# A change to a kernel

A Trainium2 kernel in raw Bass. Each change is traced through the code before it is run; then its result is given, and at the end why.

## The inputs

From the reference program:

~~~python
D_MODEL = 1024
BATCH = 1
SEQ = 1024
DEPTH = 1
DEC_BATCH = 1
DEC_SEQ = 64
PAST_LEN = 256
CHUNK = 64
N_META = 16
D_CONV = D_MODEL // 2
CONV_WIDTH = 3
RET_HEADS = 4
RET_HEAD_DIM = 128
D_RET = RET_HEADS * RET_HEAD_DIM
D_MIX = D_CONV + D_RET
D_FF = 4 * D_MODEL
ROPE_BASE = 10000.0
NORM_EPS = 1e-6
GN_EPS = 1e-5
D_IN = 3 * D_CONV + 4 * D_RET
IN_SPLITS = (D_CONV, 2 * D_CONV, 3 * D_CONV, 3 * D_CONV + D_RET, 3 * D_CONV + 2 * D_RET, 3 * D_CONV + 3 * D_RET)
kernel_name = "hymba_shortconv_retnet_stream_step"
_drawn_inputs = setup_inputs
def setup_inputs(seed: int = 0) -> dict:
    key = jax.random.key(seed)
    ks = jax.random.split(key, 14)
    f32 = jnp.float32
    return {
        "x_prompt": jax.random.normal(ks[0], (BATCH, SEQ, D_MODEL), f32),
        "x_sample": jax.random.normal(ks[1], (DEC_BATCH, DEC_SEQ, D_MODEL), f32),
        "state_conv": jax.random.normal(ks[2], (DEPTH, DEC_BATCH, CONV_WIDTH - 1, D_CONV), f32),
        "state_ret": 0.5 * jax.random.normal(ks[3], (DEPTH, DEC_BATCH, RET_HEADS, RET_HEAD_DIM, RET_HEAD_DIM), f32),
        "meta_tokens": jax.random.normal(ks[4], (N_META, D_MODEL), f32),
        "norm_mix_w": 1.0 + 0.02 * jax.random.normal(ks[5], (DEPTH, D_MODEL), f32),
        "w_in": jax.random.normal(ks[6], (DEPTH, D_MODEL, D_IN), f32) * D_MODEL ** -0.5,
        "conv_w": jax.random.normal(ks[7], (DEPTH, CONV_WIDTH, D_CONV), f32) * CONV_WIDTH ** -0.5,
        "ret_gn_w": 1.0 + 0.02 * jax.random.normal(ks[8], (DEPTH, D_RET), f32),
        "w_out": jax.random.normal(ks[9], (DEPTH, D_MIX, D_MODEL), f32) * D_MIX ** -0.5,
        "norm_ffn_w": 1.0 + 0.02 * jax.random.normal(ks[10], (DEPTH, D_MODEL), f32),
        "w_up": jax.random.normal(ks[11], (DEPTH, D_MODEL, D_FF), f32) * D_MODEL ** -0.5,
        "w_down": jax.random.normal(ks[12], (DEPTH, D_FF, D_MODEL), f32) * D_FF ** -0.5,
        "norm_final_w": 1.0 + 0.02 * jax.random.normal(ks[13], (D_MODEL,), f32),
    }
def setup_inputs(seed=0):
    import zlib
    import numpy as np
    out = dict(_drawn_inputs(seed))
    spreads = {}
    factors = {'ret_gn_w': 21.857, 'norm_ffn_w': 10.561, 'norm_final_w': 20.413, 'state_conv': 5.04}
    for name, (base, spread) in spreads.items():
        noise = np.random.default_rng([zlib.crc32(name.encode()), seed]).standard_normal(out[name].shape)
        drawn = base * np.exp(spread * noise) if base else spread * noise
        out[name] = __import__('jax').numpy.asarray(drawn.astype(out[name].dtype))
    for name, factor in factors.items():
        out[name] = (out[name] * factor).astype(out[name].dtype)
    return out
~~~

## The kernel

This version passes the check below. Parts that the changes do not touch are left out, as marked.

~~~python
from contextlib import ExitStack
import numpy as np
import concourse.bass as bass
from concourse import mybir
F32 = mybir.dt.float32
F32R = mybir.dt.float32r
ALU = mybir.AluOpType
ACT = mybir.ActivationFunctionType
P = 128
D = 1024
SEQ = 1024
SAMPLE = 64
# ... lines 13 to 16 left out
HD = 128
# ... lines 18 to 21 left out
KT = D // P
TX = META + SEQ + SAMPLE
# ... lines 24 to 27 left out
XTILES = (TX + P - 1) // P
META_AT = [META - 2, META - 1, *range(META - 2)]
SB = 384
# ... lines 31 to 41 left out
IN_BANK = {"D0": D0_BANK, "D1": D1_BANK, "P1": C21_BANK, "P6": C21_BANK, "P7": C21_BANK, "P4": C21_BANK, "P2": C11_BANK,
           "P5": C12_BANK, "P3": C12_BANK}
IN_OPENS = ["P1", "P2", "P5"]
IN_TAPS = ["P1", "P6", "P5"]
IN_SUMS = ["C11", "C22", "C12"]
I_RAW = ["A11", "A12", "A21", "A22"]
I_SUM = ["S3", "S1", "S2", "S4"]
I_HI = ["A11", "A12", "A21", "A22", "S3", "S1", "S2", "S4"]
I_LO = ["A11", "A12", "A21", "A22", "S2", "S1", "S3", "S4"]
EV_DVE = ["k.D0", "k.C11", "q.D1", "q.C22", "q.C21", "k.C12", "c.D0", "c.C11", "c.C12", "b.C21", "b.C22", "b.D1"]
EV_ACT = ["g.D0", "g.C11", "xt.D1", "xt.C22", "g.C12", "xt.C21"]
# ... lines 53 to 59 stand in the diff
BY_ACT = ["kC", "kA", "kB"]
BY_DVE = [s for s in STEPS if s not in BY_ACT]
KORDER = [0, 1, 2, 4, 5, 6, 7, 3]
# ... lines 63 to 68 left out
OPS = 7
P1, P2, P6, P5, P7, P4, P3 = range(OPS)
# ... lines 71 to 78 left out
W_RAW = {"A11": (0, 0), "A12": (0, 1), "A21": (1, 0), "A22": (1, 1)}
# ... lines 80 to 100 left out
H_OF = {P1: (0, 0), P2: (0, 0), P6: (0, 1), P3: (0, 1), P4: (1, 0), P5: (1, 1), P7: (1, 1)}
# ... lines 102 to 113 left out
def constants():
    half = HD // 2
# ... lines 116 to 134 left out
def build(nc, x_prompt, x_sample, state_conv, state_ret, meta_tokens, norm_mix_w, w_in, conv_w, ret_gn_w,
# ... lines 136 to 138 left out
    with ctx:
# ... lines 140 to 145 left out
        def sb(name, shape, at, dt=F32):
            return nc.alloc_sbuf_tensor_at(name, shape, dt, offset=at)
        xt_dram = nc.dram_tensor("xt_parts", [4, P, 4, SB], F32, kind="Internal").ap()
        tx_dram = nc.dram_tensor("tx_parts", [4, P, 4, SB], F32, kind="Internal").ap()
        r1 = region(36864 + 28672 + 2 * SLOTS * 2048)
        hn_hi = sb("hn_hi", [P, KT, TX], r1, F32R)
        hn_lo = sb("hn_lo", [P, KT, TX], r1 + 36864, F32R)
# ... lines 153 to 155 left out
        r_ih = r1 + 36864 + KT * TX * 4
# ... lines 157 to 180 left out
        y_more = sb("y_more", [P, 2, D], r_fl + 5 * 2048)
        y_first = [sb("y_first0", [P, D], r_do + P5 * 2048), sb("y_first1", [P, D], r_do + OPS * 2048 + P5 * 2048)]
        assert P7 == P5 + 1
        i_hi = {name: sb(f"i_hi_{name}", [P, 512], r_ih + 2048 * n, F32R) for n, name in enumerate(I_HI)}
        i_low = {name: r_il + 2048 * n for n, name in enumerate(["A11", "A12", "A21", "A22", "S3", "S4"])}
# ... lines 186 to 190 left out
        xr = sb("xr", [P, 4, D], r_mid + HEADS * TY * 4)
        wv_hi = sb("wv_hi", [P, KT, 512], r2, F32R)
# ... lines 193 to 198 stand in the diff
        mid = sb("mid", [P, KT, TY], r_mid)
        mid_hi = sb("mid_hi", [P, KT, TP], r2, F32R)
# ... lines 201 to 212 left out
        cw = sb("cw", [P, 3], region(12))
        hist = sb("hist", [P, 2], region(8))
# ... lines 215 to 220 stand in the diff
        r3 = place["at"]
        u = sb("u", [P, TX + 2], region((TX + 2) * 4))
        junk = sb("junk", [P, D], r3)
        cos_t = sb("cos_t", [P, TX], region(TX * 4))
        sin_t = sb("sin_t", [P, TX], region(TX * 4))
        qT = sb("qT", [P, SEQ + P], region((SEQ + P) * 4))
        kT = sb("kT", [P, SEQ + P], region((SEQ + P) * 4))
# ... lines 228 to 242 left out
        i_lo["A11"] = i_hi["S2"]
        i_lo["A12"] = i_hi["S4"]
# ... lines 245 to 251 stand in the diff
        pp = [ctx.enter_context(nc.psum_tensor(f"pp{n}", [P, 1024], F32)) for n in range(4)]
        ps = [pp[n // 2][:, n % 2 * 512:n % 2 * 512 + 512] for n in range(8)]
        def T1(t):
            return (1, 4) if t == 2 else [(2, 5), (6, 7)][t % 2]
        RET = [6, 7]
        def sem(name):
            return ctx.enter_context(nc.semaphore(name))
        eps_ready = sem("eps_ready")
# ... lines 260 to 265 stand in the diff
        v_done = sem("v_done")
        v_taken = sem("v_taken")
# ... lines 268 to 270 left out
        rope_in = sem("rope_in")
# ... lines 272 to 275 left out
        xt_done = sem("xt_done")
        hn_hi_ready = sem("hn_hi_ready")
        hn_ready = sem("hn_ready")
# ... lines 279 to 287 left out
        in_sum = sem("in_sum")
        ev_dve = sem("ev_dve")
# ... lines 290 to 296 stand in the diff
        ret_done = sem("ret_done")
        ret_act = sem("ret_act")
# ... lines 299 to 413 left out
        def tx_part(name, low):
            if name in tx_hi:
                return (tx_lo if low else tx_hi)[name][:, :, :]
            half, col = {"B11": (0, 0), "B21": (1, 0), "T1": (0, SB), "B22": (1, SB)}[name]
# ... lines 418 to 440 left out
        def h_part(p, q):
            second, nh = H_OF[p]
# ... lines 443 to 455 left out
        def x_part(name, k, low):
            if name in XT:
                return (xt_lo if low else xt_hi)[:, XT[name], k, :]
            half, col = {"B11": (0, 0), "B21": (1, 0), "T1": (0, SB), "B22": (1, SB)}[name]
# ... lines 460 to 466 left out
        LOW, HIGH = slice(0, 512), slice(512, 1024)
# ... lines 468 to 472 left out
        def _(sp):
            def load_x(t):
                if t >= 4:
                    sp.wait_ge(xt_done, 2 * (t - 3))
                for src, at, n in x_rows(X_ORDER[t]):
                    sp.dma_start(xr[at:at + n, t % 4, :], src).then_inc(x_in[t % 4], 16)
            def load_in(i, r, name, more=0):
                off = i * P + (UNITS[2 * r + (name[1] == "2")][1] + more)
                half = 4 * (name[2] == "2")
                sp.dma_start(i_raw[name][:, :].rearrange("p (k c) -> p k c", k=4),
                             w_in_t[:, half:half + 4, bass.ds(off, P)]).then_inc(iw_in[name], 16)
# ... lines 484 to 498 left out
                sp.wait_ge(ret_dve, 1 + i * len(BY_DVE) + n_dve("UC"))
                sp.dma_start(new_ret_sample[0, 0, bass.ds(i, 1), :, :].rearrange("a p c -> p (a c)"), s_new[:, :]).then_inc(s_new_out, 16)
# ... lines 501 to 508 stand in the diff
            for k in range(3, KT):
                load_wv(k)
            load_x(2)
            load_x(3)
            for name in ("A11", "A12", "A21", "A22"):
# ... lines 514 to 528 stand in the diff
            load_tx("T1")
            sp.wait_ge(v_done, XTILES)
            load_tx("T2")
            load_tx("T3")
            load_tx("T4")
            def load_out(m):
                k, nh = KORDER[m // 2], m % 2
                sp.dma_start(raw[m % 4], w_out_t[:, k, nh * 512:nh * 512 + 512]).then_inc(raw_in[m % 4], 16)
            def run(i, r):
                sp.wait_ge(in_sum, summed(i, r, "C11"))
                load_next(i, r, "A11")
                sp.wait_ge(iw_sum, n_part(I_SUM, i, r, "S4"))
                load_next(i, r, "A12")
                sp.wait_ge(blk_done, blk(i, r, "D1"))
# ... lines 543 to 546 left out
                sp.wait_ge(blk_done, blk(i, r, "P4"))
# ... lines 548 to 571 left out
            sp.dma_start(normw[:, :], norm_ffn_w[0:1, :].broadcast_to([P, D])).then_inc(normw_in, 16)
# ... lines 573 to 581 left out
            def load_w(g, name, at):
                a, half = W_RAW[name]
                sp.dma_start(fo_raw[:, at, :].rearrange("p (k c) -> p k c", k=4),
                             w_up_t[:, 4 * half:4 * half + 4, bass.ds((g * 2 + a) * P, P)]).then_inc(ww_in[name], 16)
# ... lines 586 to 607 left out
            def next_loads(g, last):
# ... lines 609 to 612 left out
                sp.wait_ge(prod_done, NPROD * g + n_prod(P2, 3))
                load_w(g + 1, "A22", W_AT["A22"])
                sp.wait_ge(f_sum_pool, 4 * g + F_SUMS.index("S4") + 1)
# ... lines 616 to 622 left out
                else:
                    sp.wait_ge(prod_done, NPROD * g + n_prod(P7, 3))
# ... lines 625 to 632 left out
            sp.dma_start(normw[:, :], norm_final_w.rearrange("(a n) -> a n", a=1).broadcast_to([P, D])).then_inc(normw_in, 16)
            def store(p, sl):
                t = FIN[p]
                dst = y_prompt[0, t * P:(t + 1) * P, :] if t < SEQ // P else y_sample[0]
                sp.dma_start(dst[:, sl], y_buf(p, rows(t), sl)).then_inc(y_out[p % 4], 16)
# ... lines 638 to 649 left out
        def _(act):
            def w_high(i, r, name):
# ... lines 652 to 658 left out
                act.activation(i_hi[name][:, :], i_raw[name][:, :], ACT.Copy).then_inc(iw_hi, 1)
# ... lines 660 to 662 left out
            def tx_high(name):
                act.wait_ge(tx_in[name], 16)
                act.activation(tx_part(name, False), tx_raw_part(name), ACT.Copy).then_inc(tx_hi_ready, 1)
            def root(t):
# ... lines 667 to 672 left out
                act.activation(small[0:n, t % 4, 1:2], small[0:n, t % 4, 0:1], ACT.Sqrt, scale=1.0 / D,
                               bias=eps[0:n, :]).then_inc(sd_ready, 1)
            def hi_half(t, b):
                n = xrows(t)
                act.wait_ge(xt_done, 2 * t + b + 1)
                at = X_ORDER[t] * P
# ... lines 679 to 687 stand in the diff
            def take_v(t):
                n = xrows(t)
                act.wait_ge(v_done, t + 1)
                if t == XTILES - 1:
                    act.wait_ge(pad_ready, 1)
                dst = v8[0:n, :, :] if t == XTILES - 1 else mid[0:n, 0:HEADS, X_ORDER[t] * P:X_ORDER[t] * P + P]
                act.activation(dst, ps[t % 2 * 3][0:n, :].rearrange("p (a c) -> p a c", a=HEADS),
                               ACT.Copy).then_inc(v_taken, 1)
# ... lines 696 to 700 left out
            hi_half(0, 0)
            root(1)
            hi_half(0, 1)
            for k in range(3, KT):
# ... lines 705 to 710 stand in the diff
            hi_parts(3)
            root(4)
            take_v(1)
            for t in range(2, XTILES):
                if t + 2 < XTILES:
                    hi_parts(t + 2)
                if t + 3 < XTILES:
                    root(t + 3)
# ... lines 719 to 724 stand in the diff
                if name == "P1":
                    act.wait_ge(iw_sum, n_part(I_SUM, i, r, "S3"))
                act.activation(i_taps[name][:, 0:SB], ps[IN_BANK[name]][:, 0:SB], ACT.Copy).then_inc(in_tap, 1)
            def evict(i, uname, what):
                un = [x[0] for x in UNITS].index(uname)
                n_bank, col, n = place_of(un, what)
                if what in IN_SUMS:
                    act.wait_ge(in_sum, summed(i, 1, what))
                else:
                    act.wait_ge(blk_done, blk(i, 1, "P4" if what == "C21" else what))
                bank = ps[n_bank]
                if uname == "g":
                    act.activation(vm(i + 4, col, n), bank[:, 0:n], ACT.Silu).then_inc(ev_act, 1)
                elif what != "D1":
                    if what == "C22":
                        act.wait_ge(ev_dve, NX + i * NX)
                    act.activation(u[:, META + col:META + col + n], bank[:, 0:n], ACT.Copy).then_inc(ev_act, 1)
                else:
                    act.wait_ge(ev_dve, NX + i * NX)
                    m = SEQ - col
                    act.activation(u[:, META + col:META + SEQ], bank[:, 0:m], ACT.Copy)
                    act.activation(u[:, META + SEQ + 2:TX + 2], bank[:, m:m + SAMPLE], ACT.Copy)
                    act.activation(u[:, META - 2:META], bank[:, m + SAMPLE:n], ACT.Copy).then_inc(ev_act, 1)
            def take_step(i, name):
# ... lines 749 to 760 left out
                elif name in ("oC", "oA", "oB"):
                    w, n = (1, SAMPLE) if name == "oC" else (4, P)
                    act.wait_ge(var_ready, i * 3 + ["oC", "oA", "oB"].index(name) + 1)
                    act.activation(small[0:n, 1, 0:w], small[0:n, 0, 0:w], ACT.Sqrt).then_inc(gsd_ready, 1)
            def tap0(i, j):
                a, w, off = [(0, SB, META - 2), (SB, SB, META - 2 + SB), (DIRECT, DW, META - 2 + DIRECT)][j]
                if j == 0:
                    act.wait_ge(ev_dve, evd(i, "c.C11"))
                    act.wait_ge(ret_done, i * NS + n_step("oB"))
                    act.wait_ge(head_in, 16 * 5 * (i + 1))
                    act.activation(u[:, META + SEQ:META + SEQ + 2], hist[:, :], ACT.Copy).then_inc(act_step, 1)
# ... lines 772 to 778 left out
            def split_out(m):
                act.wait_ge(raw_in[m % 4], 16 * (m // 4 + 1))
                if m == 0:
                    act.wait_ge(blk_done, blk(HEADS - 1, 2, "P5"))
                if m == 8:
                    act.wait_ge(blk_done, blk(HEADS - 1, 2, "P3"))
                act.activation(wo_hi[:, m // 2, m % 2 * 512:m % 2 * 512 + 512], raw[m % 4], ACT.Copy).then_inc(wo_hi_ready, 1)
            def mid_high(n):
                k = KORDER[n]
                if k < 3:
                    act.wait_ge(blk_done, blk(HEADS - 1, 2, "P6" if k < 2 else "P7"))
                elif k == 3:
                    act.wait_ge(ev_dve, evd(HEADS - 1, "b.D1"))
                elif k == 7:
                    act.wait_ge(ret_dve, 1 + len(BY_DVE) * HEADS)
                elif k > 4:
                    act.wait_ge(blk_done, blk(HEADS - 1, 2, "P4"))
                act.activation(mid_hi[:, k, 0:TY], mid[:, k, :], ACT.Copy).then_inc(mix_hi_ready, 1)
            def run(i, r, first, last):
                more = not (last and r + 1 == RUNS)
                def steps(place):
                    for name in AFTER.get((r, place), []):
                        take_step(i, name)
# ... lines 802 to 809 stand in the diff
                w_high(i, r, "S1")
                if first and r == 0:
                    tx_high("T2")
                take_tap(i, r, "P1")
                w_high(i, r, "S2")
                steps("P1")
                w_high(i, r, "S4")
                if r == 1:
                    evict(i, "g", "C11")
                steps("P2")
                if first and r == 0:
                    tx_high("T3")
# ... lines 822 to 826 left out
                steps("D1")
# ... lines 828 to 830 left out
                if first and r == 0:
                    tx_high("T4")
                take_tap(i, r, "P5")
                if r == 2:
                    tap0(i, 0)
                    if last:
                        split_out(0)
                        split_out(1)
                        mid_high(0)
# ... lines 840 to 845 stand in the diff
                    steps("P6")
                    steps("P5")
                    evict(i, "xt", "C22")
                    steps("P7")
                    evict(i, "g", "C12")
                    evict(i, "xt", "C21")
                    steps("P4")
            def iteration(i, first, last):
                for r in range(RUNS):
                    run(i, r, first, last)
            iteration(0, True, False)
# ... lines 857 to 863 stand in the diff
            def ht_hi(p):
                t = OUT_TILES[p]
                n = rows(t)
                act.wait_ge(ht_done, p + 1)
                for b in range(2):
                    act.activation(mid_hi[:, 4 * b:4 * b + 4, t * P:t * P + n],
                                   ps[HT_PAIRS[p % 2][b]][:, 0:4 * n].rearrange("p (k c) -> p k c", k=4),
                                   ACT.Copy).then_inc(ht_hi_ready, 1)
            def rms(p):
# ... lines 873 to 881 left out
                act.activation(fin[0:n, t, 2:3], fin[0:n, t, 0:1], ACT.Identity, scale=1.0 / D, bias=eps[0:n, :]).then_inc(ms2_ready, 1)
                act.wait_ge(ms2_ready, 3 * p + 3)
                act.activation(fin[0:n, t, 3:4], fin[0:n, t, 1:2], ACT.Sqrt, scale=1.0 / D, bias=fin[0:n, t, 2:3]).then_inc(sd2_ready, 1)
            def w_hi_part(g, name, first=False):
# ... lines 886 to 890 left out
                act.activation(fo_hi[:, at, :], fo_raw[:, at, :], ACT.Copy).then_inc(ww_hi, 1)
# ... lines 892 to 904 left out
            def d_hi(g, name):
# ... lines 906 to 910 left out
                act.activation(do_hi[:, i, :], do_raw[:, i, :], ACT.Copy).then_inc(d_hi_ready, 1)
            def f_hi(g, name, parts):
# ... lines 913 to 916 left out
                if name in SMALL:
                    i = SMALL.index(name)
                    act.activation(sf_hi(i), sf_raw(i), ACT.Copy).then_inc(f_hi_ready, 1)
                else:
                    act.activation(fo_hi[:, A_AT[name], :], fo_raw[:, A_AT[name], :], ACT.Copy).then_inc(f_hi_ready, 1)
# ... lines 922 to 939 left out
            def f_direct(g, a):
                act.wait_ge(up_done, NUP * g + n_up(["D0", "D1"][a]))
# ... lines 942 to 945 left out
            def f_c21(g):
                act.wait_ge(up_done, NUP * g + n_up("P4"))
# ... lines 948 to 955 left out
            def tap_copy(g, name):
# ... lines 957 to 959 left out
                act.activation(tap(name), ps[UP_BANK[name]][:, 0:SB], ACT.Copy).then_inc(tap_ready, 1)
            def xt_hi_part(name):
                act.wait_ge(xt_in[name], 16)
                act.activation(xt_part(name, xt_hi, mid_hi), xt_part(name, xt_raw, mid_lo_raw), ACT.Copy).then_inc(xt_hi_ready, 1)
# ... lines 964 to 1029 left out
            def fold(nh):
                act.activation([do_hraw, do_raw][nh][0:SAMPLE, P4, :], h[SAMPLE:P, TILES - 1, nh * 512:nh * 512 + 512],
                               ACT.Copy).then_inc(fold_in, 1)
# ... lines 1033 to 1040 left out
            def final_root(p):
# ... lines 1042 to 1044 left out
                act.activation(fin[0:n, t, 3:4], fin[0:n, t, 0:1], ACT.Sqrt, scale=1.0 / D, bias=eps[0:n, :]).then_inc(fin_sd, 1)
            def final_scale(p):
# ... lines 1047 to 1052 left out
                act.activation(y_buf(p, n, HIGH), src, ACT.Copy, scale=fin[0:n, t, 0:1]).then_inc(y_scaled, 1)
            def final_last():
# ... lines 1055 to 1059 left out
                act.activation(fin[:, t, 2:3], fin[:, t, 0:1], ACT.Identity, scale=1.0 / D, bias=eps[:, :]).then_inc(fin_step, 1)
# ... lines 1061 to 1063 left out
                act.activation(fin[:, t, 3:4], fin[:, t, 1:2], ACT.Sqrt, scale=1.0 / D, bias=fin[:, t, 2:3]).then_inc(fin_sd, 1)
                act.wait_ge(fin_weighted, 1)
                act.wait_ge(fin_rec, LAST + 1)
                act.activation(y_buf(LAST, P, HIGH), y_buf(LAST, P, HIGH), ACT.Copy, scale=fin[:, t, 0:1]).then_inc(y_last, 1)
                act.wait_ge(y_last, 1)
                act.dma_start(y_prompt[0, t * P:(t + 1) * P, HIGH], y_buf(LAST, P, HIGH)).then_inc(y_out[LAST % 4], 16)
            def last_group(g):
# ... lines 1071 to 1092 left out
                act.activation(fo_hi[:, REST, :], h[:, FIN[LAST], HIGH], ACT.Copy).then_inc(rest_hi_ready, 1)
# ... lines 1094 to 1097 left out
                act.activation(sf(3), ident[:, :], ACT.Copy).then_inc(rest_ready, 1)
# ... lines 1099 to 1109 left out
        def _(dve):
# ... lines 1111 to 1121 left out
            def w_low(i, r, name):
                dve.wait_ge(iw_hi, n_part(I_HI, i, r, name))
                uses = {"A21": "S1", "A22": "S2", "S3": "S2", "S2": "S4"}
                if name in uses:
                    dve.wait_ge(iw_sum, n_part(I_SUM, i, r, uses[name]))
                if name == "A11":
                    dve.wait_ge(blk_done, blk(i, r - 1, "P6"))
                elif name == "A12":
                    dve.wait_ge(blk_done, blk(i, r - 1, "P3"))
                dve.tensor_tensor(i_lo[name][:, :], i_raw[name][:, :], i_hi[name][:, :].bitcast(F32), ALU.subtract).then_inc(iw_ready, 1)
# ... lines 1132 to 1136 left out
            def tx_low(name, count):
                dve.wait_ge(tx_hi_ready, count)
                dve.tensor_tensor(tx_part(name, True), tx_raw_part(name), tx_part(name, False).bitcast(F32), ALU.subtract).then_inc(tx_ready, 1)
# ... lines 1140 to 1146 left out
            dve.sem_inc(ww_ready, 4)
            dve.sem_inc(f_ready, 1)
            dve.sem_inc(s_new_out, 1)
# ... lines 1150 to 1161 stand in the diff
                n = xrows(t)
                dve.wait_ge(hn_hi_ready, 2 * t + b + 1)
                sl = (slice(None), slice(4 * b, 4 * b + 4), slice(X_ORDER[t] * P, X_ORDER[t] * P + n))
                dve.tensor_tensor(hn_lo[sl], ps[T1(t)[b]][:, 0:4 * n].rearrange("p (k c) -> p k c", k=4),
                                  hn_hi[sl].bitcast(F32), ALU.subtract).then_inc(hn_ready, 1)
# ... lines 1167 to 1174 left out
            def rotary(dst, bank, col, n, at, before):
                dve.tensor_tensor(dst[:, at:at + n], bank[:, 0:n], cos_t[:, col:col + n], ALU.mult)
                dve.wait_ge(ev_dve, before)
# ... lines 1178 to 1183 stand in the diff
            lo_half(0, 0)
            wv_lo_part(2)
# ... lines 1186 to 1195 left out
            for t in range(4, XTILES):
                lo_parts(t)
                if t + 1 < XTILES:
# ... lines 1199 to 1204 stand in the diff
                    dve.wait_ge(in_tap, tapped(i, r, "P1"))
                    dve.wait_ge(blk_done, blk(i, r, "P2"))
                    dve.tensor_tensor(ps[C11_BANK][:, 0:SB], ps[C11_BANK][:, 0:SB], i_taps["P1"][:, 0:SB], ALU.add).then_inc(in_sum, 1)
                elif name == "C22":
                    dve.wait_ge(in_tap, tapped(i, r, "P5"))
                    dve.wait_ge(blk_done, blk(i, r, "P7"))
# ... lines 1211 to 1216 left out
            def evict(i, uname, what):
                un = names.index(uname)
                r = un // 2
                n_bank, col, n = place_of(un, what)
                if what in IN_SUMS:
                    dve.wait_ge(in_sum, summed(i, r, what))
                else:
                    dve.wait_ge(blk_done, blk(i, r, "P4" if what == "C21" else what))
                bank = ps[n_bank]
                if uname in ("k", "q"):
                    at = EV_DVE.index(uname + "." + what)
                    rotary(kT if uname == "k" else qT, bank, col, n, col, NX + i * NX + at).then_inc(ev_dve, 1)
                elif uname == "c":
                    dve.wait_ge(ev_act, i * len(EV_ACT) + len(EV_ACT))
                    m = min(n, SEQ - col)
                    ins = dve.tensor_tensor(u[:, META + col:META + col + m], bank[:, 0:m], u[:, META + col:META + col + m], ALU.mult)
                    if m < n:
                        dve.tensor_tensor(u[:, META + SEQ + 2:TX + 2], bank[:, m:m + SAMPLE], u[:, META + SEQ + 2:TX + 2], ALU.mult)
                        ins = dve.tensor_tensor(u[:, META - 2:META], bank[:, m + SAMPLE:n], u[:, META - 2:META], ALU.mult)
                    ins.then_inc(ev_dve, 1)
                else:
                    dve.tensor_tensor(vm(i, col, n), bank[:, 0:n], vm(i, col, n), ALU.mult).then_inc(ev_dve, 1)
# ... lines 1239 to 1251 left out
            def take_step(i, name):
# ... lines 1253 to 1276 left out
                elif name in ("oC", "oA", "oB"):
# ... lines 1278 to 1291 left out
                    dve.wait_ge(gsd_ready, i * 3 + ["oC", "oA", "oB"].index(name) + 1)
# ... lines 1293 to 1304 left out
            def split_out(m):
                dve.wait_ge(wo_hi_ready, m + 1)
                sl = (slice(None), m // 2, slice(m % 2 * 512, m % 2 * 512 + 512))
                dve.tensor_tensor(wo_lo[sl], raw[m % 4], wo_hi[sl].bitcast(F32), ALU.subtract).then_inc(wo_ready, 1)
            def mid_low(n):
                k = KORDER[n]
                dve.wait_ge(mix_hi_ready, n + 1)
                dve.tensor_tensor(mid_hi[:, k, TY:TP], mid[:, k, SEQ:TY], mid_hi[:, k, SEQ:TY].bitcast(F32), ALU.subtract)
                dve.tensor_tensor(mid_lo[:, k, 0:SEQ], mid[:, k, 0:SEQ], mid_hi[:, k, 0:SEQ].bitcast(F32), ALU.subtract).then_inc(mix_ready, 1)
            def run(i, r, first, last):
                more = not (last and r + 1 == RUNS)
                def steps(place):
                    for name in AFTER.get((r, place), []):
                        if name in BY_DVE:
# ... lines 1319 to 1350 stand in the diff
                block_sum(i, r, "C22")
                if r == 0:
                    evict(i, "q", "C22")
                steps("P7")
                if last and r == 2:
                    mid_low(0)
# ... lines 1357 to 1364 left out
                if r == 0:
                    evict(i, "q", "C21")
                    evict(i, "k", "C12")
                if r == 2:
                    evict(i, "c", "C12")
                    if last:
                        conv(i, 0)
                    evict(i, "b", "C21")
                    if last:
# ... lines 1374 to 1379 stand in the diff
                    evict(i, "b", "D1")
            def iteration(i, first, last):
                for r in range(RUNS):
                    run(i, r, first, last)
# ... lines 1384 to 1388 left out
                chain["base"] = (i - 1) * LINKS
                iteration(i, False, False)
# ... lines 1391 to 1397 stand in the diff
            def residual(p):
                t = OUT_TILES[p]
# ... lines 1400 to 1410 left out
                for nh in range(2):
                    sl = slice(nh * 512, nh * 512 + 512)
# ... lines 1413 to 1428 left out
            def ht_lo(p):
                t = OUT_TILES[p]
                n = rows(t)
                for b in range(2):
                    dve.wait_ge(ht_hi_ready, 2 * p + b + 1)
                    sl = (slice(None), slice(4 * b, 4 * b + 4), slice(t * P, t * P + n))
# ... lines 1435 to 1437 left out
            def w_lo_part(g, name, first=False):
                dve.wait_ge(ww_hi, 8 * g + (W_POS0[name] if first else W_HI.index(name) + 1))
# ... lines 1440 to 1591 left out
            def final_add(g, p, nh):
                t = FIN[p]
                sl = [LOW, HIGH][nh]
                bank = ps[FIN_PAIRS[p % 4][nh]]
                dve.wait_ge(prod_done, NPROD * g + 2 * p + nh + 2)
                if t == TILES - 1:
                    link(dve.tensor_tensor(h[0:SAMPLE, t, sl], bank[0:SAMPLE, :], h[0:SAMPLE, t, sl], ALU.add))
                    dve.tensor_tensor(h[0:SAMPLE, t, sl], bank[SAMPLE:P, :], h[0:SAMPLE, t, sl], ALU.add).then_inc(fin_add, 1)
                else:
                    dve.tensor_tensor(bank, bank, h[:, t, sl], ALU.add).then_inc(fin_add, 1)
# ... lines 1602 to 1606 left out
            def final_half(p, nh):
                t = FIN[p]
                n = rows(t)
                sl = [LOW, HIGH][nh]
# ... lines 1611 to 1616 left out
            def last_group(g):
# ... lines 1618 to 1627 left out
                for nh in range(2):
                    sl = slice(nh * 512, nh * 512 + 512)
# ... lines 1630 to 1665 left out
        def _(pool):
            def pair_parts(n):
# ... lines 1668 to 1676 left out
                for i, (second, half) in enumerate([(0, 0), (1, 1), (1, 0), (0, 1)]):
                    hi, lo = block_of(second, half)
# ... lines 1679 to 1683 left out
                pool.wait_ge(part_step, 7 * n + 6)
                pool.tensor_tensor(parts[1], parts[1], parts[0], ALU.subtract).then_inc(part_step, 1)
# ... lines 1686 to 1706 stand in the diff
                pool.wait_ge(iw_in["A11"], 16 * (i * RUNS + r + 1))
                pool.wait_ge(iw_in["A21"], 16 * (i * RUNS + r + 1))
                pool.wait_ge(blk_done, blk(i, r - 1, "P7"))
                pool.tensor_tensor(w["S3"], w["A11"], w["A21"], ALU.subtract).then_inc(iw_sum, 1)
# ... lines 1711 to 1714 left out
                pool.wait_ge(iw_sum, n_part(I_SUM, i, r, "S3"))
                pool.tensor_tensor(w["S2"], w["A22"], w["S3"], ALU.subtract).then_inc(iw_sum, 1)
# ... lines 1717 to 1719 left out
                pool.tensor_tensor(w["S4"], w["A12"], w["S2"], ALU.subtract).then_inc(iw_sum, 1)
            def group(g):
# ... lines 1722 to 1728 left out
                pool.tensor_tensor(d["T3"], b12, d["B22"], ALU.subtract).then_inc(d_sum, 1)
                pool.wait_ge(dr_in["B11"], 16 * g + 16)
                pool.tensor_tensor(d["T1"], b12, d["B11"], ALU.subtract).then_inc(d_sum, 1)
                pool.wait_ge(d_sum, 4 * g + 2)
                pool.tensor_tensor(d["T2"], d["B22"], d["T1"], ALU.subtract).then_inc(d_sum, 1)
                pool.wait_ge(dr_in["B21"], 16 * g + 16)
                pool.wait_ge(d_sum, 4 * g + 3)
                pool.tensor_tensor(d["T4"], d["B21"], d["T2"], ALU.subtract).then_inc(d_sum, 1)
                pool.wait_ge(fr_ready, 6 * g + 4)
                pool.tensor_tensor(f_s["S3"], a21, a11, ALU.subtract).then_inc(f_sum_pool, 1)
# ... lines 1739 to 1741 left out
                pool.tensor_tensor(f_s["S2"], a22, f_s["S3"], ALU.add).then_inc(f_sum_pool, 1)
                pool.wait_ge(f_sum_pool, 4 * g + 3)
                pool.tensor_tensor(f_s["S4"], a12, f_s["S2"], ALU.subtract).then_inc(f_sum_pool, 1)
# ... lines 1745 to 1747 left out
                pool.tensor_tensor(w["S3"], w["A11"], w["A21"], ALU.subtract).then_inc(ww_sum, 1)
# ... lines 1749 to 1751 left out
                pool.tensor_tensor(w["S2"], w["A22"], w["S3"], ALU.subtract).then_inc(ww_sum, 1)
                pool.wait_ge(ww_in["A12"], 16 * g + 32)
                pool.wait_ge(prod_done, NPROD * g + n_prod(P7, 3))
                pool.wait_ge(ww_sum, 4 * g + 2)
                pool.tensor_tensor(w["S4"], w["A12"], w["S2"], ALU.subtract).then_inc(ww_sum, 1)
                pool.wait_ge(prod_done, NPROD * g + n_prod(P4, 3))
# ... lines 1758 to 1762 left out
            pool.memset(kT[:, TX:SEQ + P], 0.0)
            pool.memset(qT[:, TY:SEQ + P], 0.0)
            pool.memset(smC[:, :], 0.0)
# ... lines 1766 to 1773 stand in the diff
            for n in range(PAIRS):
                pair_parts(n)
# ... lines 1776 to 1786 left out
        def _(pe):
# ... lines 1788 to 1794 left out
            def transposed_x(t):
                n = xrows(t)
# ... lines 1797 to 1802 stand in the diff
                    if k % 4 == 3:
                        last.then_inc(xt_done, 1)
            def keep_warm(parts):
                pe.matmul(ps[0][:, 0:parts * P], on[:, 0, :], on[:, 0:parts, :].rearrange("p c e -> p (c e)"), start=True, stop=True)
            def v_part(t, ks):
                n = xrows(t)
                out = ps[t % 2 * 3][0:n, :]
                for k in ks:
# ... lines 1811 to 1814 left out
                    if t == 0 and k == 0:
                        pe.wait_ge(hn_hi_ready, 1)
                        pe.matmul(out, hn_hi[:, 0, 0:P], wv_hi[:, 0, :], start=True, stop=False)
                        pe.matmul(out, hn_hi[:, 0, 0:P], wv_lo[:, 0, :], start=False, stop=False)
                        pe.wait_ge(hn_ready, 1)
                        pe.matmul(out, hn_lo[:, 0, 0:P], wv_hi[:, 0, :], start=False, stop=False)
                        continue
                    if k % 4 == 0:
                        pe.wait_ge(hn_ready, 2 * t + k // 4 + 1)
                    at = X_ORDER[t] * P
                    last = passes(out, hn_hi[:, k, at:at + n], hn_lo[:, k, at:at + n], wv_hi[:, k, :], wv_lo[:, k, :],
                                  start=k == 0, stop=k == KT - 1)
                if k == KT - 1:
                    last.then_inc(v_done, 1)
# ... lines 1829 to 1834 stand in the diff
            keep_warm(2)
            v_part(0, range(0, 3))
            transposed_x(1)
# ... lines 1838 to 1843 left out
            for t in range(2, XTILES):
# ... lines 1845 to 1848 left out
            pe.wait_ge(v_taken, XTILES - 1)
            names = [x[0] for x in UNITS]
            def bank_free(i, r, name):
                what = {"D0": "D0", "P1": "C21", "P2": "C11", "D1": "D1", "P5": "C12"}.get(name)
                if what:
                    second = what in ("D1", "C21")
                    if r == 0:
                        pe.wait_ge(ev_dve, evd_before(i, "cb"[second] + "." + what))
                    elif r == 1:
                        pe.wait_ge(ev_dve, evd(i, "kq"[second] + "." + what))
                    else:
                        pe.wait_ge(ev_act, eva(i, ["g", "xt"][second] + "." + what))
            def step(i, name):
# ... lines 1862 to 1876 left out
                elif name == "kC":
                    pe.wait_ge(ev_dve, evd(i, "k.D0"))
# ... lines 1879 to 1883 left out
                elif name in ("UA", "UB"):
                    pe.wait_ge(ret_act, i * len(BY_ACT) + n_act("kA" if name == "UA" else "kB"))
                    for c in range(4):
                        last = pe.matmul(out[:, c * HD:(c + 1) * HD], kd[:, c, :], v(c0 + c), start=True, stop=True)
                elif name == "sC":
                    pe.wait_ge(ev_dve, evd(i, "q.D1"))
# ... lines 1890 to 1899 left out
                elif name in ("oA", "oB"):
                    pe.wait_ge(ret_dve, 1 + i * len(BY_DVE) + n_dve("sA" if name == "oA" else "sB"))
# ... lines 1902 to 1907 left out
                else:
                    pe.wait_ge(ret_dve, 1 + i * len(BY_DVE) + n_dve("oA" if name == "tA" else "oB"))
# ... lines 1910 to 1923 left out
            def product(i, r, name):
                part, tokens = UP_OPERANDS[name]
                pe.wait_ge(iw_ready, n_part(I_LO, i, r, part))
                if name == "P1":
                    pe.wait_ge(v_taken, XTILES)
# ... lines 1929 to 1957 left out
            def out_part(p, i, k):
                t = OUT_TILES[p]
                for nh in range(2):
                    sl = slice(nh * 512, nh * 512 + 512)
# ... lines 1962 to 1981 left out
            for i, k in enumerate(KORDER):
                pe.wait_ge(wo_ready, 2 * i + 2)
                pe.wait_ge(mix_ready, i + 1)
                for p in range(TRIO):
                    if i == 0 and p == 0:
                        pe.wait_ge(ev_dve, evd(HEADS - 1, "c.C11"))
# ... lines 1988 to 1992 left out
            pe.wait_ge(ev_dve, evd(HEADS - 1, "b.D1"))
# ... lines 1994 to 2033 left out
            def direct(g, a):
                out = ps[UP_BANK[["D0", "D1"][a]]][:, 0:TY - DIRECT]
                if a == 0:
                    pe.wait_ge(dve_add, NDVE * (g - 1) + n_dve_add(P4, 0))
# ... lines 2038 to 2047 left out
            def up_product(g, name):
# ... lines 2049 to 2053 left out
                if name == "P1":
                    pe.wait_ge(dve_add, NDVE * (g - 1) + n_dve_add(P4, 1))
# ... lines 2056 to 2202 left out
~~~

## The check

Each version is built for the chip and then run in the instruction-level simulator with its race detector on. The run must end, and the outputs must be finite and agree with the reference within bounds. A version can fail by a data race, a semaphore race, a deadlock, NaN or inf, wrong values, a read of memory that it has not written, or a refusal by the build. The simulator fills memory that was never written with NaN and refuses most reads of bytes that still belong to an earlier tile.

## Change 1, to the kernel above

~~~diff
--- before.py
+++ after.py
@@ -53,7 +53,7 @@
 PIECES = 3
 X_ORDER = [0, 3, 1, 4, 2, 5, 6, 7, 8]
 AFTER = {(1, "D0"): ["kC"], (1, "P1"): ["kA"], (1, "P2"): ["UC"], (1, "D1"): ["UA"], (1, "P6"): ["sC"], (1, "P5"): ["sA", "oC"],
-         (1, "P7"): ["oA"], (1, "P4"): ["kB"], (2, "D0"): ["tC"], (2, "P1"): ["UB"], (2, "P2"): ["tA", "sB"], (2, "D1"): ["oB"],
+         (1, "P7"): ["oA"], (1, "P4"): ["kB"], (2, "D0"): ["tC", "UB"], (2, "P1"): ["tA"], (2, "P2"): ["sB"], (2, "D1"): ["oB"],
          (2, "P7"): ["tB"]}
 STEPS = [name for place in AFTER.values() for name in place]
 NS = len(STEPS)
@@ -193,6 +193,7 @@
         wv_lo = sb("wv_lo", [P, KT, 512], r2 + KT * 2048, F32R)
         wv_raw = sb("wv_raw", [P, KT, 512], r2 + KT * 2048)
         normx = sb("normx", [P, D], r2 + 2 * KT * 2048)
+        norm_row = sb("norm_row", [1, D], r_ih)
         tx_hi = {name: sb(f"tx_hi_{name}", [P, 4, SB], r2 + 12288 * n, F32R) for n, name in enumerate(["T2", "T3", "T4"])}
         tx_lo = {name: sb(f"tx_lo_{name}", [P, 4, SB], r2 + 12288 * n + 6144, F32R) for n, name in enumerate(["T2", "T3", "T4"])}
         tx_raw = {name: sb(f"tx_raw_{name}", [P, 4, SB], r2 + 12288 * n + 6144) for n, name in enumerate(["T2", "T3", "T4"])}
@@ -215,6 +216,7 @@
         r_f1 = region(512)
         f1_parts = sb("f1_parts", [P, P], r_f1, F32R)
         f1_raw = sb("f1_raw", [P, P], r_f1)
+        ones_row = sb("ones_row", [1, P], r_f1)
         r_conv = region(64)
         ncp = sb("ncp", [P, HEADS, 2], r_conv)
         ncs = sb("ncs", [P, HEADS, 2], r_conv + 32)
@@ -245,7 +247,7 @@
         i_taps = {name: i_raw[{"P1": "A11", "P6": "S2", "P5": "S1"}[name]] for name in IN_TAPS}
         raw = [buf[:, a:a + 512] for buf in (cos_t, sin_t) for a in (0, 512)]
         late_parts = [sb(f"late_part{n}", [P, 512], at)[:, :] for n, at in enumerate([r_kd, r_on, i_low["S1"], i_low["S2"]])]
-        h_parts = [[buf[:, a:a + 512] for buf in (qT, kT) for a in (0, 512)], late_parts]
+        h_parts = [[buf[:, a:a + 512] for buf in (qT, kT) for a in (0, 512)], late_parts, raw]
         place["at"] = r3
         h = sb("h", [P, TILES, D], region(TILES * D * 4))
         assert max(end2, place["at"]) <= nc.sbuf_usable_end, (end2, place["at"], nc.sbuf_usable_end)
@@ -260,6 +262,9 @@
         warm_ready = sem("warm_ready")
         pad_ready = sem("pad_ready")
         normx_in = sem("normx_in")
+        row_ready = sem("row_ready")
+        normx_done = sem("normx_done")
+        hraw_ready = sem("hraw_ready")
         wv_in = [sem(f"wv_in{n}") for n in range(KT)]
         wv_hi_ready = sem("wv_hi_ready")
         wv_lo_ready = sem("wv_lo_ready")
@@ -290,7 +295,7 @@
         ev_act = sem("ev_act")
         hpart_step = sem("hpart_step")
         hpart_sum = sem("hpart_sum")
-        hpart_out = [sem(f"hpart_out{n}") for n in range(2)]
+        hpart_out = sem("hpart_out")
         tx_in = {name: sem(f"tx_in_{name}") for name in ("T1", "T2", "T3", "T4")}
         tx_hi_ready = sem("tx_hi_ready")
         tx_ready = sem("tx_ready")
@@ -501,8 +506,8 @@
             def state_end(i):
                 sp.wait_ge(ret_dve, 1 + i * len(BY_DVE) + n_dve("UB"))
                 sp.dma_start(new_ret_prompt[0, 0, bass.ds(i, 1), :, :].rearrange("a p c -> p (a c)"), st[:, 8 % 5, :]).then_inc(s_end_out, 16)
+            sp.dma_start(norm_row[:, :], norm_mix_w[0:1, :]).then_inc(normx_in, 16)
             load_x(0)
-            sp.dma_start(normx[:, :], norm_mix_w[0:1, :].broadcast_to([P, D])).then_inc(normx_in, 16)
             for k in range(3):
                 load_wv(k)
             load_x(1)
@@ -514,15 +519,13 @@
                 load_in(0, 0, name)
             for t in range(4, XTILES):
                 load_x(t)
-                if t == 5:
-                    sp.dma_start(cos_t[:, :], c_cos).then_inc(rope_in, 16)
-                    sp.dma_start(sin_t[:, :], c_sin).then_inc(rope_in, 16)
             for n in range(PIECES):
                 sp.wait_ge(hpart_sum, n + 1)
                 for a in range(4):
-                    sp.dma_start(tx_dram[a, :, :, n * P:(n + 1) * P], h_parts[n % 2][a].rearrange("p (k c) -> p k c", k=4)).then_inc(hpart_out[n % 2], 16)
-            sp.wait_ge(hpart_out[0], 128)
-            sp.wait_ge(hpart_out[1], 64)
+                    sp.dma_start(tx_dram[a, :, :, n * P:(n + 1) * P], h_parts[n][a].rearrange("p (k c) -> p k c", k=4)).then_inc(hpart_out, 16)
+            sp.wait_ge(hpart_out, 64 * PIECES)
+            sp.dma_start(cos_t[:, :], c_cos).then_inc(rope_in, 16)
+            sp.dma_start(sin_t[:, :], c_sin).then_inc(rope_in, 16)
             def load_tx(name):
                 sp.dma_start(tx_raw_part(name), tx_dram[int(name[1]) - 1]).then_inc(tx_in[name], 16)
             sp.wait_ge(v_done, 6)
@@ -679,9 +682,14 @@
                 act.activation(hn_hi[:, 4 * b:4 * b + 4, at:at + n],
                                ps[T1(t)[b]][:, 0:4 * n].rearrange("p (k c) -> p k c", k=4),
                                ACT.Copy).then_inc(hn_hi_ready, 1)
+            def raw_half(t, b):
+                act.activation(h_parts[t // 2][[[0, 3], [2, 1]][t % 2][b]], ps[T1(t)[b]][:, :], ACT.Copy).then_inc(hraw_ready, 1)
             def hi_parts(t):
                 hi_half(t, 0)
                 hi_half(t, 1)
+                if t < 2 * PIECES:
+                    raw_half(t, 0)
+                    raw_half(t, 1)
             def wv_hi_part(k):
                 act.wait_ge(wv_in[k], 16)
                 act.activation(wv_hi[:, k, :], wv_raw[:, k, :], ACT.Copy).then_inc(wv_hi_ready, 1)
@@ -705,6 +713,8 @@
                 wv_hi_part(k)
             hi_parts(1)
             root(2)
+            raw_half(0, 0)
+            raw_half(0, 1)
             take_v(0)
             root(3)
             hi_parts(2)
@@ -719,6 +729,8 @@
                 if t == 6:
                     for name in ("A11", "A12", "A21", "A22"):
                         w_high(0, 0, name)
+                if t == XTILES - 1:
+                    tx_high("T1")
                 take_v(t)
             def take_tap(i, r, name):
                 act.wait_ge(blk_done, blk(i, r, name))
@@ -802,8 +814,6 @@
                 if not (first and r == 0):
                     w_high(i, r, "A22")
                 w_high(i, r, "S3")
-                if first and r == 0:
-                    tx_high("T1")
                 if r == 1:
                     evict(i, "g", "D0")
                 steps("D0")
@@ -840,6 +850,9 @@
                         split_out(2)
                         split_out(3)
                         mid_high(1)
+                        split_out(4)
+                        split_out(5)
+                        mid_high(2)
                     tap0(i, 1)
                     tap0(i, 2)
                 if r == 1:
@@ -857,7 +870,7 @@
             with act.Fori(1, HEADS - 1) as i:
                 iteration(i, False, False)
             iteration(HEADS - 1, False, True)
-            for n in range(2, KT):
+            for n in range(3, KT):
                 split_out(2 * n)
                 split_out(2 * n + 1)
                 mid_high(n)
@@ -1150,12 +1163,13 @@
             dve.sem_inc(s_end_out, 1)
             dve.memset(eps[:, :], EPS).then_inc(eps_ready, 1)
             dve.memset(on[:, :, :], 0.0).then_inc(warm_ready, 1)
+            dve.memset(ones_row[:, :], 1.0).then_inc(row_ready, 1)
             def normed(t):
                 n = xrows(t)
                 dve.wait_ge(sd_ready, t + 1)
                 link(dve.reciprocal(small[0:n, t % 4, 2:3], small[0:n, t % 4, 1:2]))
                 if t == 0:
-                    dve.wait_ge(normx_in, 16)
+                    dve.wait_ge(row_ready, 2)
                 dve.scalar_tensor_tensor(xr[0:n, t % 4, :], xr[0:n, t % 4, :], small[0:n, t % 4, 2:3], normx[0:n, :],
                                          ALU.mult, ALU.mult).then_inc(xn_ready, 1)
             def lo_half(t, b):
@@ -1178,6 +1192,8 @@
                 dve.tensor_tensor(rot[0:64, 0:n], bank[64:128, 0:n], sin_t[0:64, col:col + n], ALU.mult)
                 link(dve.tensor_tensor(rot[64:128, 0:n], bank[0:64, 0:n], sin_t[64:128, col:col + n], ALU.mult))
                 return dve.tensor_tensor(dst[:, at:at + n], dst[:, at:at + n], rot[:, 0:n], ALU.add)
+            dve.wait_ge(normx_done, 1)
+            dve.tensor_copy(normx[:, :], pp[3][:, :]).then_inc(row_ready, 1)
             normed(0)
             wv_lo_part(0)
             wv_lo_part(1)
@@ -1199,6 +1215,7 @@
                     normed(t + 1)
             w_low(0, 0, "A11")
             w_low(0, 0, "A12")
+            tx_low("T1", 1)
             dve.wait_ge(rope_in, 32)
             def block_sum(i, r, name):
                 if name == "C11":
@@ -1319,32 +1336,41 @@
                             take_step(i, name)
                 w_low(i, r, "A21")
                 w_low(i, r, "A22")
-                if r != 1:
-                    evict(i, "kxc"[r], "D0")
+                if r == 2:
+                    evict(i, "c", "D0")
                 steps("D0")
+                steps("P1")
                 if first and r == 0:
-                    tx_low("T1", 1)
+                    evict(i, "k", "D0")
                     tx_low("T2", 2)
-                steps("P1")
                 block_sum(i, r, "C11")
                 w_low(i, r, "S2")
-                if r != 1:
-                    evict(i, "kxc"[r], "C11")
+                if r == 0 and not first:
+                    evict(i, "k", "D0")
+                elif r == 2:
+                    evict(i, "c", "C11")
                 steps("P2")
                 w_low(i, r, "S1")
+                if first and r == 0:
+                    tx_low("T3", 3)
+                    w_low(i, r, "S3")
+                    evict(i, "k", "C11")
+                    w_low(i, r, "S4")
+                    tx_low("T4", 4)
+                elif r == 0:
+                    evict(i, "k", "C11")
+                    w_low(i, r, "S3")
+                    w_low(i, r, "S4")
+                else:
+                    steps("D1")
+                    w_low(i, r, "S3")
+                    w_low(i, r, "S4")
                 if r == 0:
                     evict(i, "q", "D1")
-                steps("D1")
-                w_low(i, r, "S3")
-                w_low(i, r, "S4")
-                if first and r == 0:
-                    tx_low("T3", 3)
                 if more:
                     w_low_next(i, r, "A11")
                 steps("P6")
                 steps("P5")
-                if first and r == 0:
-                    tx_low("T4", 4)
                 if last and r == 2:
                     split_out(0)
                     split_out(1)
@@ -1374,6 +1400,9 @@
                         split_out(2)
                         split_out(3)
                         mid_low(1)
+                        split_out(4)
+                        split_out(5)
+                        mid_low(2)
                     conv(i, 1)
                     evict(i, "b", "C22")
                     conv(i, 2)
@@ -1391,7 +1420,7 @@
             assert chain["n"] == start + 2 * LINKS, chain["n"] - start
             chain.update(n=start + (HEADS - 1) * LINKS, base=0)
             iteration(HEADS - 1, False, True)
-            for n in range(2, KT):
+            for n in range(3, KT):
                 split_out(2 * n)
                 split_out(2 * n + 1)
                 mid_low(n)
@@ -1686,21 +1715,14 @@
                 pool.wait_ge(part_step, 7 * n + 7)
                 pool.tensor_tensor(parts[3], parts[3], parts[1], ALU.subtract).then_inc(part_sum, 1)
             def token_parts(n):
-                buf = h_parts[n % 2]
-                pool.wait_ge(hn_ready, 4 * n + 4)
-                if n >= 2:
-                    pool.wait_ge(hpart_out[n % 2], 64 * (n // 2))
-                for a, (second, half) in enumerate([(0, 0), (1, 1), (1, 0), (0, 1)]):
-                    sl = (slice(None), slice(4 * half, 4 * half + 4), slice((n + 3 * second) * P, (n + 3 * second + 1) * P))
-                    pool.tensor_tensor(buf[a].rearrange("p (k c) -> p k c", k=4), hn_hi[sl].bitcast(F32), hn_lo[sl].bitcast(F32),
-                                       ALU.add).then_inc(hpart_step, 1)
-                pool.wait_ge(hpart_step, 7 * n + 4)
+                buf = h_parts[n]
+                pool.wait_ge(hraw_ready, 4 * n + 4)
                 pool.tensor_tensor(buf[0], buf[2], buf[0], ALU.subtract).then_inc(hpart_step, 1)
-                pool.wait_ge(hpart_step, 7 * n + 5)
+                pool.wait_ge(hpart_step, 3 * n + 1)
                 pool.tensor_tensor(buf[2], buf[1], buf[2], ALU.subtract).then_inc(hpart_step, 1)
-                pool.wait_ge(hpart_step, 7 * n + 6)
+                pool.wait_ge(hpart_step, 3 * n + 2)
                 pool.tensor_tensor(buf[1], buf[1], buf[0], ALU.subtract).then_inc(hpart_step, 1)
-                pool.wait_ge(hpart_step, 7 * n + 7)
+                pool.wait_ge(hpart_step, 3 * n + 3)
                 pool.tensor_tensor(buf[3], buf[3], buf[1], ALU.subtract).then_inc(hpart_sum, 1)
             def weight_sums(i, r):
                 w = {name: i_raw[name][:, :] for name in I_LO}
@@ -1766,8 +1788,7 @@
             pool.memset(kdC[:, :, :], 0.0).then_inc(pad_ready, 1)
             for n in range(PIECES):
                 token_parts(n)
-            pool.wait_ge(hpart_out[0], 128)
-            pool.wait_ge(hpart_out[1], 64)
+            pool.wait_ge(hpart_out, 64 * PIECES)
             with pool.Fori(0, HEADS) as i:
                 for r in range(RUNS):
                     weight_sums(i, r)
@@ -1797,6 +1818,9 @@
                 pe.wait_ge(xn_ready, t + 1)
                 if t >= 3:
                     pe.wait_ge(hn_ready, 2 * (t - 1))
+                    pe.wait_ge(hraw_ready, 2 * min(t - 1, 6))
+                elif t == 1:
+                    pe.wait_ge(row_ready, 2)
                 for k in range(KT):
                     last = pe.transpose(ps[T1(t)[k // 4]][:, k % 4 * n:k % 4 * n + n],
                                         xr[0:n, t % 4, k * P:(k + 1) * P], ident[0:n, 0:n])
@@ -1829,6 +1853,11 @@
             pe.wait_ge(warm_ready, 1)
             keep_warm(4)
             keep_warm(2)
+            pe.wait_ge(row_ready, 1)
+            pe.wait_ge(normx_in, 16)
+            for nh in range(2):
+                last = pe.matmul(ps[6 + nh], ones_row[:, :], norm_row[:, nh * 512:nh * 512 + 512], start=True, stop=True)
+            last.then_inc(normx_done, 1)
             pe.wait_ge(ident_ready, 1)
             keep_warm(3)
             transposed_x(0)
~~~

### Trace

1. The hunks, in order.
- `AFTER`: `UB` moves from (2,"P1") to (2,"D0"), `tA` to P1, and `sB` stays at P2.
- New buffers: `norm_row` [1,1024] at `r_ih`, and `ones_row` [1,128] at `r_f1`. `h_parts` gains `raw` (slices of `cos_t` and `sin_t`) as a third set.
- Semaphores: `row_ready`, `normx_done`, `hraw_ready`, and a single `hpart_out`.
- SP: loads one norm row, and loads the rope tables after the part stores.
- ACT: `raw_half` copies PSUM to `h_parts`; `tx_high("T1")` moves earlier; output split n=2 moves earlier.
- DVE: memsets `ones_row`, copies `pp[3]` to `normx`, does `tx_low("T1")` earlier, and reorders run 0.
- Pool: `token_parts` loses its four adds.
- PE: gains two broadcast matmuls into banks 6 and 7, and new waits in `transposed_x`.

2. `AFTER` order. `STEPS` flattens to kC,kA,UC,UA,sC,sA,oC,oA,kB,tC,UB,tA,sB,oB,tB both before and after. The step numbers and the `n_dve` and `n_step` counts therefore stay put. `UB` needs `kB`, which comes in run 1. Closed.

3. Norm broadcast.
- `ones_row` is written by the DVE memset (`row_ready` 1). `norm_row` is written by the DMA (`normx_in` 16). PE waits for both.
- The shapes are 1x128 stationary and 1x512 moving, with one bank per matmul, into `ps[6]` and `ps[7]`. The last matmul increments `normx_done`, and matmuls complete in program order.
- DVE waits for `normx_done`, copies [128,1024] and raises `row_ready` to 2. Both increments come from one queue.
- `T1(1)` is (6,7), and `transposed_x(1)` waits for 2. `T1(0)` = (2,5) and `T1(2)` = (1,4) are untouched.
- `norm_row` lies under `i_hi` A11 and A12. Those are written by `w_high` at t=6, long after `xt_done`, which descends from `normx_done`. Closed.

4. Does the part indexing still match? The old order was buf0=(second 0, half 0), buf1=(1,1), buf2=(1,0), buf3=(0,1). Even t takes [0,3] and odd t takes [2,1]; `X_ORDER` 0,3,1,4,2,5 makes odd t the second block. For t=0, b=0 goes to 0 and b=1 to 3; for t=3, b=0 goes to 2 and b=1 to 1; t=5 goes into set 2. All six are 128-row tiles, so `[:, :]` is fully written. The values match.

5. `hraw_ready` counts. ACT order is raw(1,*) → 2, raw(0,*) → 4, t=2 → 6, t=3 → 8, t=4 → 10, t=5 → 12. Pool waits for 4, 8 and 12.
- PE t=3 reuses banks 6 and 7 of t=1 and waits for 4.
- t=4 reuses 2 and 5 of t=0 and waits for 6.
- t=7 reuses 6 and 7 of t=5 and waits for 12; t=8 waits for 12.
The counts cover every rewrite of a bank by PE.

6. Pool chain. `hpart_step` rises twice per n only: the first two subtracts increment it and so does the third, giving 3 per piece; the last one increments `hpart_sum`. The waits 3n+1, 3n+2, 3n+3 match.

7. Overlays. `late_parts[1]` is on `r_on`, which `keep_warm` reads. ACT writes it after `xt_done` 8, the point the old `hn_ready` 8 also implied; no later `keep_warm` shows in the printed lines. `cos_t` and `sin_t` get their tables only after `hpart_out` reaches 192, the sum of all twelve stores. `i_low` S1 and S2 are rewritten after Pool sums, and those wait for 192. Closed.

8. Does early `tx_high("T1")` deadlock? It needs `tx_in` T1. SP issues that load after `hpart_out` 192 and `v_done` 6. Pool needs `hraw_ready` 12, reached in `hi_parts(5)` at t=3. ACT reaches t=8 with all of those possible. DVE's `tx_low("T1", 1)` and `rope_in` follow. No cycle.

9. DVE run 0. Low parts still come as A21,A22,S2,S1,S3,S4, and evictions as k.D0,k.C11,q.D1. T4's high part needs, at most, products fed by parts already made. Closed on the printed lines.

10. Output split n=2. `mid_high(2)` has k=2 and waits for P7. `split_out(4)` needs `raw_in[0]` at 32, which follows DVE split 0. SP's placement of that load is left out. Nothing printed makes a cycle.

11. Who else reads a bank while `raw_half` reads it? ACT issues `hi_half(t,0)`, `hi_half(t,1)`, `raw_half(t,0)`, `raw_half(t,1)`. DVE's `lo_half(t,b)` waits only for `hn_hi_ready` 2t+b+1, then reads `ps[T1(t)[b]]`. Take t=2: banks 1 and 4. After `hn_hi_ready` 5, DVE may read bank 1; after 6, bank 4. ACT then reads bank 1 and bank 4 again, on all four quadrants. Does ACT wait for `hn_ready`? `raw_half` has no wait. Does DVE wait for `hraw_ready`? `lo_half` has none; only PE and Pool do. So the two reads are unordered.

12. Is a read against a read harmless? There is no data hazard. However, the Trainium skill's PSUM page counts ScalarE-read with VectorE-read on one bank and quadrant as a collision that errors and returns wrong data. Before the change, the sole ACT read of each half preceded DVE's through `hn_hi_ready`. The duration of each copy staggers them roughly, but if DVE is late with `lo_half(t,0)`, it meets `raw_half(t,0)`.

13. Weighing. Counts, indices, overlays and queue cycles close. The standing fault is the unordered ACT and DVE reads of one PSUM bank, met for every t from 0 to 5. The doubt is whether the detector treats two reads as a conflict; if it does not, the version probably passes. The forecast is a PSUM bank conflict.

Verdict before the run: it fails with a data race (chance of passing: 46 in 100).

### Result

The version failed with a data race.

~~~text
PsumBankConflict: PSUM bank conflict (core 0): DVE READ(pp3) and the earlier Activation READ(pp3) both use PSUM bank 6, partitions 0-31, and nothing orders them: the earlier instruction is Activation instruction #18 and engine DVE is only synchronized with Activation instructions through #16.
Prior Instruction I-626 : ACT Activation out=[dt.float32@kT_123_set:[[1152, 128], [1, 512]]] in=[dt.float32@pp3_set:[[1024, 128], [1, 512]], 0, 1, 0] func=ActivationFunctionType.Copy  update:S[hraw_ready]++1
Current Instruction I-1920 : DVE TensorTensor wait:S[hn_hi_ready]>=3 out=[dt.float32r@hn_lo_50_set+384:[[8832, 128], [1104, 4], [1, 128]]] in=[dt.float32@pp3_set:[[1024, 128], [1, 512]], dt.float32@hn_hi_49_set+384:[[8832, 128], [1104, 4], [1, 128]]] op=AluOpType.subtract  update:S[hn_ready]++1
~~~

## Trying a fix

Steps 11 and 12 found this fault. The message shows it at `t == 1`: I-626 is `raw_half(1, 0)`, I-1920 is `lo_half(1, 0)` with `hn_hi_ready` 3, both reading bank 6. From `t == 1` DVE must wait for the raw copy; at `t == 0` ACT must wait instead, since `transposed_x(1)` follows PE's `hn_ready` 1 wait.

~~~diff
--- before.py
+++ after.py
@@ -684,4 +684,6 @@
                                ACT.Copy).then_inc(hn_hi_ready, 1)
             def raw_half(t, b):
+                if t == 0:
+                    act.wait_ge(hn_ready, b + 1)
                 act.activation(h_parts[t // 2][[[0, 3], [2, 1]][t % 2][b]], ps[T1(t)[b]][:, :], ACT.Copy).then_inc(hraw_ready, 1)
             def hi_parts(t):
@@ -1176,4 +1178,6 @@
                 n = xrows(t)
                 dve.wait_ge(hn_hi_ready, 2 * t + b + 1)
+                if 0 < t < 2 * PIECES:
+                    dve.wait_ge(hraw_ready, b + 1 if t == 1 else 2 * t + b + 1)
                 sl = (slice(None), slice(4 * b, 4 * b + 4), slice(X_ORDER[t] * P, X_ORDER[t] * P + n))
                 dve.tensor_tensor(hn_lo[sl], ps[T1(t)[b]][:, 0:4 * n].rearrange("p (k c) -> p k c", k=4),
~~~

The raw copies count 1, 2 for tile 1, 3, 4 for tile 0, then `2 * t + b + 1`, so each bank's two reads are ordered for all six tiles. No cycle shows: raw copies from tile 1 on follow their high halves without a wait, and `take_v(0)` already depends on `hn_ready` 2. The risk is another race that this one hid, in the moved `tx_high`, the new overlays or the reordered run 0. Chance of passing: 77 in 100.

The patched version passed the check.

The run bears out the cause: with the two reads of each bank half ordered for all six tiles, the version passes, though it was not run on a chip. The patch cures the fault and keeps the whole change. "From `t == 1` DVE must wait" is too strong: the bank rule is met by either order of the two reads. Whether a wait on ACT could close a cycle at those tiles rests on left-out lines of the DVE queue. From `t == 1` to `t == 5`, `lo_half(t, 0)` now also waits behind `hi_half(t, 1)` on ACT. The two waits were tested together, so neither is proven alone.

## Why change 1 failed

The Trainium skill's PSUM page gives the rule: two engines may not touch one bank and quadrant at the same time, reads included. On trn2 it measured ScalarE-read with VectorE-read raising `PSUM_COLLISION` on 20 of 20 executes, mostly with wrong data, so a chip would be harmed whenever the reads overlap. Before the change, ACT read each half once, and `hn_hi_ready` put DVE's read after it.

The trace in hindsight. Step 11 decided it, with step 12 giving the rule. Its example was t=2; the message shows the same path at t=1.

Step 6 is false in "rises twice per n only": three subtracts increment `hpart_step`, so it rises 3 per piece, as the same step then says.

Step 13's "met for every t from 0 to 5" is too wide for bank 2. At `t == 0` the two reads of bank 2 were already ordered: `raw_half(0, 0)` follows ACT's wait for tile 1's `xt_done`, and PE transposes tile 1 only after its wait for `hn_ready` 1, which `lo_half(0, 0)` raises. Whether the reads of bank 5 were ordered as well rests on left-out lines.

The result settles step 13's doubt: the checker does count two reads as a conflict. Step 9's "T4's high part needs, at most, products fed by parts already made" and step 10's placement of the `raw_in` loads rested on left-out lines. The patched version keeps those lines unchanged and passes.

To carry over. When a change adds a second read of a PSUM bank on one engine after the instruction whose semaphore releases another engine to that bank, check that something orders the new read with the other engine's access, before it or after it, wherever both touch the same quadrant, since on trn2 two reads also collide.
